# A change to a kernel

A Trainium2 kernel in Tile for eight cores. Each change is traced through the code before it is run; then its result is given, and at the end why.

## The inputs

From the reference program:

~~~python
D_MODEL = 1024
BATCH = 1
SEQ = 512
DEPTH = 2
A_HEADS = 4
A_HEAD_DIM = 256
A_WIDTH = A_HEADS * A_HEAD_DIM
A_CHUNK = 64
CONV_WIDTH = 4
B_GROUPS = 4
B_GROUP_DIM = 256
B_WIDTH = B_GROUPS * B_GROUP_DIM
POOL_WINDOWS = (2, 4, 8, 16)
C_HEADS = 16
C_HEAD_DIM = 64
C_WIDTH = C_HEADS * C_HEAD_DIM
KV_RANK = 256
IDX_HEADS = 4
IDX_DIM = 64
TOP_K_MAX = 256
Q_BLOCK = 128
NUM_BUCKETS = 32
MAX_DISTANCE = 128
EPS = 1e-6
N_EVEN = (DEPTH + 1) // 2
N_ODD = DEPTH // 2
EVEN_SPLITS = (A_WIDTH, A_WIDTH, A_WIDTH, A_WIDTH, A_WIDTH, 2 * A_HEADS, B_WIDTH, B_WIDTH)
EVEN_IN = sum(EVEN_SPLITS)
ODD_SPLITS = (C_WIDTH, KV_RANK, IDX_HEADS * IDX_DIM, IDX_DIM, IDX_HEADS, C_WIDTH)
ODD_IN = sum(ODD_SPLITS)
kernel_name = 'hybrid_mlstm_pool_dsa_gated'
_drawn_inputs = setup_float32
def setup_float32(seed: int = 0) -> dict:
    key = jax.random.key(0)
    ks = jax.random.split(key, 20)
    nrm = jax.random.normal
    f32 = jnp.float32
    b_i = 0.1 * nrm(ks[4], (N_EVEN, A_HEADS), f32)
    b_f = jnp.linspace(3.0, 6.0, A_HEADS, dtype=f32)[None] + 0.1 * nrm(ks[5], (N_EVEN, A_HEADS), f32)
    return {
        'x': nrm(ks[0], (BATCH, SEQ, D_MODEL), f32),
        'e_norm': 1.0 + 0.02 * nrm(ks[1], (N_EVEN, D_MODEL), f32),
        'e_w_in': nrm(ks[2], (N_EVEN, D_MODEL, EVEN_IN), f32) * D_MODEL ** -0.5,
        'e_conv': nrm(ks[3], (N_EVEN, CONV_WIDTH, 2 * A_WIDTH), f32) * CONV_WIDTH ** -0.5,
        'e_b_if': jnp.concatenate([b_i, b_f], axis=-1),
        'e_g_head': 1.0 + 0.02 * nrm(ks[6], (N_EVEN, A_HEADS, A_HEAD_DIM), f32),
        'e_w_pool': nrm(ks[7], (N_EVEN, B_GROUPS, B_GROUP_DIM, B_GROUP_DIM), f32) * B_GROUP_DIM ** -0.5,
        'e_s_pool': 1.0 + 0.02 * nrm(ks[8], (N_EVEN, B_WIDTH), f32),
        'e_w_out': nrm(ks[9], (N_EVEN, A_WIDTH + B_WIDTH, D_MODEL), f32) * (A_WIDTH + B_WIDTH) ** -0.5,
        'o_norm': 1.0 + 0.02 * nrm(ks[10], (N_ODD, D_MODEL), f32),
        'o_w_in': nrm(ks[11], (N_ODD, D_MODEL, ODD_IN), f32) * D_MODEL ** -0.5,
        'o_g_kv': 1.0 + 0.02 * nrm(ks[12], (N_ODD, KV_RANK), f32),
        'o_w_uk': nrm(ks[13], (N_ODD, KV_RANK, C_WIDTH), f32) * KV_RANK ** -0.5,
        'o_w_uv': nrm(ks[14], (N_ODD, KV_RANK, C_WIDTH), f32) * KV_RANK ** -0.5,
        'o_g_q': 1.0 + 0.02 * nrm(ks[15], (N_ODD, C_HEAD_DIM), f32),
        'o_g_k': 1.0 + 0.02 * nrm(ks[16], (N_ODD, C_HEAD_DIM), f32),
        'o_w_out': nrm(ks[17], (N_ODD, C_WIDTH, D_MODEL), f32) * C_WIDTH ** -0.5,
        'rel_bias': 0.5 * nrm(ks[18], (NUM_BUCKETS, C_HEADS), f32),
    }
def setup_float32(seed=0):
    import zlib
    import numpy as np
    out = dict(_drawn_inputs(seed))
    spreads = {}
    factors = {'e_norm': 2.727,
     'e_g_head': 5.667,
     'e_s_pool': 6.663,
     'o_norm': 5.295,
     'o_g_kv': 8.0,
     'o_g_q': 8.0,
     'o_g_k': 8.0}
    for name, (base, spread) in spreads.items():
        noise = np.random.default_rng([zlib.crc32(name.encode()), seed]).standard_normal(out[name].shape)
        drawn = base * np.exp(spread * noise) if base else spread * noise
        out[name] = __import__('jax').numpy.asarray(drawn.astype(out[name].dtype))
    for name, factor in factors.items():
        out[name] = (out[name] * factor).astype(out[name].dtype)
    return out
def setup_inputs():
    return {k: jnp.asarray(v).astype(jnp.bfloat16) for k, v in setup_float32(0).items()}
~~~

## The kernel

This version passes the check below. Parts that the changes do not touch are left out, as marked.

~~~python
import math
from contextlib import ExitStack
import ml_dtypes
import numpy as np
import concourse.bass as bass
from concourse import mybir
from concourse.libnrt import (
    TRN2_NUM_CORES_PER_NODE,
    PhysicalAddress,
    get_dma_mask_from_physical,
    logical_to_physical_core_id,
)
from concourse.kernels.custom_comms.mesh import (
    tile_mesh_allgather_device,
    tile_mesh_alltoall_device,
)
AF = mybir.ActivationFunctionType
ALU = mybir.AluOpType
AX = mybir.AxisListType
F32 = mybir.dt.float32
BF = mybir.dt.bfloat16
FH = mybir.dt.float16
G = [list(range(8))]
EPS = 1e-6
NODE = TRN2_NUM_CORES_PER_NODE
def input_shard_spec():
    return {
        "e_g_head": (None, ("core_a", "core_b"), "hbm"),
        "e_s_pool": (None, ("core_a", "core_b", "hbm")),
        "e_w_pool": (None, ("core_a", "core_b"), None, "hbm"),
    }
def pair_exchange(tc, out, in_):
    with tc.collective(replica_groups=G, shared_outs=[out], sems=2) as cc:
        arrived, passed = cc.sems
        sig = cc.remote_sem_update_broadcast(passed).ins
        for arm in tc.SwitchCoreId([mybir.EngineType.Pool]):
            node = arm.node_id_4 & 1
            me = arm.pa.phys % NODE
            local = next(
                lg for lg in range(NODE)
                if logical_to_physical_core_id(lg, node, trn_type="TRN2") == me
            )
            peer = logical_to_physical_core_id(local ^ 1, node, trn_type="TRN2")
            mask = get_dma_mask_from_physical(me, peer)
            assert bin(mask).count("1") == 16
            pa = PhysicalAddress.from_phys(peer)
            cc.remote_dma_fused([
                bass.RemoteDMATransfer(
                    dma_engine_mask=mask,
                    srcs=[in_],
                    dsts=[bass.Dst(out, rid=pa.rid, pnc=pa.pnc, write_sem=arrived.sem)],
                    alu_op=bass.HOSTGEN_ALU_COPY,
                )
            ])
        cc.wait_inc(arrived, 16, acquire=[out])
        cc.wait_inc(passed, sig.remote_sem_inc(), acquire=[out])
def _tables():
    bf = ml_dtypes.bfloat16
# ... lines 59 to 61 left out
    ii = np.tile(e64, (2, 2))
# ... lines 63 to 68 left out
    blk = np.kron(np.eye(2, dtype=np.float32), np.ones((64, 64), np.float32))
# ... lines 70 to 93 left out
def kernel(tc, ins, outs):
    nc = tc.nc
    V, A, P, T, SY = nc.vector, nc.scalar, nc.gpsimd, nc.tensor, nc.sync
    ds = bass.ds
# ... lines 98 to 104 left out
    ftab = nc.dram_tensor("ftab", [16, 1024], BF)
    vD = nc.dram_tensor("vD", [512, 1024], FH)
    pid = nc.sync.partition_id()
    ENG = {mybir.EngineType.PE, mybir.EngineType.Activation, mybir.EngineType.DVE}
    with ExitStack() as st:
        st.enter_context(tc.manual_schedule(engines=ENG))
        cp = st.enter_context(tc.sbuf_pool(name="cp", bufs=1))
        wout = cp.tile([128, 16, 1024], BF, name="wout")
        owin = cp.tile([128, 8, 2628], BF, name="owin")
        BT = cp.tile([128, 8, 512], BF, name="BT")
        identb = cp.tile([128, 128], BF, name="identb")
        identh = cp.tile([128, 128], FH, name="identh")
        matb = cp.tile([128, 5, 128], BF, name="matb")
        matf = cp.tile([128, 3, 128], F32, name="matf")
        onesf = cp.tile([128, 128], F32, name="onesf")
        onesb = cp.tile([128, 128], BF, name="onesb")
        mhalf = cp.tile([128, 4], F32, name="mhalf")
        pcore = cp.tile([128, 158], F32, name="pcore")
        prm0 = cp.tile([128, 8], F32, name="prm0")
        prm = cp.tile([128, 22], F32, name="prm")
        ctile = cp.tile([128, 256], F32, name="ctile")
        xown = cp.tile([128, 1024], BF, name="xown")
        acc = cp.tile([128, 512], F32, name="acc")
        ydA = cp.tile([128, 8, 130], BF, name="ydA")
        ydB = cp.tile([128, 8, 128], BF, name="ydB")
        identf, tri, iif = matf[:, 0, :], matf[:, 1, :], matf[:, 2, :]
        blk = matb[:, 4, :]
        pp = st.enter_context(tc.psum_pool(name="pp", bufs=1))
        turn_ = [0]
        def ps(shape, dt=F32, b=None):
            if b is None:
                turn_[0] += 1
                b = turn_[0] % 8
            return pp.tile(shape, dt, tag="b%d" % b, name="ps")
        def keep_warm(n, src, b=None):
            p = ps([128, 512], b=b)
            for _ in range(n):
                T.matmul(p[:], lhsT=src[:, 0:128], rhs=src, start=True, stop=True)
        with ExitStack() as s0:
# ... lines 144 to 146 left out
            def big():
                return tp.tile([128, 512], F32, tag="big", name="big")
            prow0 = lp.tile([8, 128], BF, name="prow0")
            prow = lp.tile([22, 128], BF, name="prow")
            xs = lp.tile([128, 4, 1024], BF, name="xs")
            xhi = lp.tile([128, 8, 512], BF, name="xhi")
            xlo = lp.tile([128, 8, 512], BF, name="xlo")
            win = [lp.tile([128, 8, 128], BF, name="win%d" % i) for i in range(6)]
            wv = lp.tile([128, 8, 136], BF, name="wv")
            wp_ = lp.tile([128, 2, 128], BF, name="wp_")
            bif = lp.tile([128, 8], BF, name="bif")
            psrc = lp.tile([128, 4, 512], BF, name="psrc")
            pdst = lp.tile([128, 4, 512], BF, name="pdst")
            usrc = lp.tile([128, 2, 512], BF, name="usrc")
            udst = lp.tile([128, 2, 512], BF, name="udst")
            ysA = lp.tile([128, 8, 130], BF, name="ysA")
            ysB = lp.tile([128, 8, 128], BF, name="ysB")
# ... lines 164 to 168 left out
            ow3 = ins["o_w_in"][0].rearrange("(k p) n -> p k n", p=128)
            def wload(i, base):
                SY.dma_start(out=win[i][:], in_=w3[:, :, ds(base + pid * 128, 128)])
            def after(t, probe):
                P.tensor_copy(out=t, in_=probe)
            SY.dma_start(out=xs[:, 0, :], in_=x3[:, 0, :])
            SY.dma_start(out=identb[:], in_=d_ident[:, :])
            for j in range(1, 4):
                SY.dma_start(out=xs[:, j, :], in_=x3[:, j, :])
            SY.dma_start(out=prow0[:], in_=ins["e_norm"][0].rearrange("(k p) -> k p", p=128))
            SY.dma_start(out=wv[:, :, 128:136], in_=w3[:, :, 5120:5128])
            SY.dma_start(out=wv[:, :, 0:128], in_=w3[:, :, ds(2048 + pid * 128, 128)])
            wload(0, 0)
            SY.dma_start(out=matf[:], in_=d_matf[:, :, :])
            SY.dma_start(out=prow[0:4, :], in_=ins["e_conv"][0][:, ds(pid * 128, 128)])
            SY.dma_start(out=prow[4:8, :], in_=ins["e_conv"][0][:, ds(1024 + pid * 128, 128)])
# ... lines 185 to 197 left out
            oh = lp.tile([32, 1024], BF, name="oh")
            rb = lp.tile([32, 16], BF, name="rb")
# ... lines 200 to 216 left out
            ssx = lp.tile([128, 4], F32, name="ssx")
            rst = lp.tile([128, 4], F32, name="rst")
            def square(j):
                junk = tj.tile([128, 1024], BF, tag="junk", name="junk")
                A.activation(junk[:], xs[:, j, :], AF.Square, accum_out=ssx[:, j:j + 1])
            def vsquare(j):
                junk = tj.tile([128, 1024], BF, tag="junk", name="junk")
                V.tensor_tensor_reduce(out=junk[:], in0=xs[:, j, :], in1=xs[:, j, :], op0=ALU.mult, op1=ALU.add,
                                       scale=1.0, scalar=0.0, accum_out=ssx[:, j:j + 1])
# ... lines 226 to 230 left out
            V.tensor_copy(out=prm0[:], in_=pst[:])
            def xT(k):
                pt = ps([128, 512], BF, 3 + k % 5)
                for j in range(4):
                    T.transpose(pt[:, j * 128:(j + 1) * 128], xs[:, j, k * 128:(k + 1) * 128], identb[:])
                A.activation(xhi[:, k, :], pt[:], AF.Copy, scale=prm0[:, k:k + 1])
                V.scalar_tensor_tensor(out=xlo[:, k, :], in0=pt[:], scalar=prm0[:, k:k + 1], in1=xhi[:, k, :],
                                       op0=ALU.mult, op1=ALU.subtract)
            def projk(p, i, k):
                T.matmul(p[:], lhsT=win[i][:, k, :], rhs=xhi[:, k, :], start=(k == 0), stop=False)
                T.matmul(p[:], lhsT=win[i][:, k, :], rhs=xlo[:, k, :], start=False, stop=(k == 7))
            def proj(i, b):
                p = ps([128, 512], b=b)
                for k in range(8):
                    projk(p, i, k)
                return p
            def diag_of(eng, col, row):
                dg = row.rearrange("p (j f) -> p j f", j=4)
                eng.tensor_tensor(out=dg, in0=identb[:].unsqueeze(1).to_broadcast([128, 4, 128]),
                                  in1=col.unsqueeze(2).to_broadcast([128, 4, 128]), op=ALU.mult)
                return row
            def bcast_mm(dgs, b):
                pb = ps([128, 512], b=b)
                for i, dg in enumerate(dgs):
                    T.matmul(pb[:], lhsT=onesb[:], rhs=dg, start=(i == 0),
                             stop=(i == len(dgs) - 1))
                return pb
            vhi = lp.tile([128, 4, 128], BF, name="vhi")
            vlo = lp.tile([128, 4, 128], BF, name="vlo")
            gat8 = lp.tile([128, 4, 8], F32, name="gat8")
            gat = lp.tile([128, 4, 2], F32, name="gat")
            half = lp.tile([128, 2], F32, name="half")
            rsB = lp.tile([128, 512], F32, name="rsB")
            cbq = lp.tile([128, 520], F32, name="cbq")
            cbk = lp.tile([128, 520], F32, name="cbk")
            ub = lp.tile([128, 520], F32, name="ub")
            sa = lp.tile([128, 520], F32, name="sa")
            sb = lp.tile([128, 520], F32, name="sb")
            c4 = lambda n: lp.tile([128, 4], F32, name=n)
            ab, lf, pre, bcol, acol, mcol, em, den = (
                c4(n) for n in ("ab", "lf", "pre", "bcol", "acol", "mcol", "em", "den"))
            rsh = lp.tile([128, 4], BF, name="rsh")
            rsl = lp.tile([128, 4], BF, name="rsl")
            ach = lp.tile([128, 4], BF, name="ach")
# ... lines 275 to 288 left out
            for k in range(8):
                if k + 4 < 8:
                    xT(k + 4)
# ... lines 292 to 296 left out
                projk(pq, 0, k)
                if k == 5:
# ... lines 299 to 301 left out
                if k == 6:
                    prb = bcast_mm(dgs, 7)
                    A.copy(out=rsB[:], in_=prb[:])
            for jj in range(2):
                V.tensor_tensor(out=gat8[:, 2 * jj:2 * jj + 2, :], in0=pv[jj][:, :, 128:136],
# ... lines 307 to 315 left out
            def evac(p, cb, i):
                V.tensor_tensor(out=cb[:, 8:520], in0=p[:], in1=rsB[:], op=ALU.mult)
                c = big()
                A.activation(c[:], cb[:, 8:520], AF.Copy, scale=prm[:, 4 * i + 3:4 * i + 4])
                return c
            def tap(c, cb, i, j):
                V.scalar_tensor_tensor(out=c[:], in0=cb[:, 5 + j:517 + j], scalar=prm[:, 4 * i + j:4 * i + j + 1],
                                       in1=c[:], op0=ALU.mult, op1=ALU.add)
            def tanh(c):
                th = big()
                A.activation(th[:], c[:], AF.Tanh, scale=0.5)
                return th
            def silu_mul(c, th):
                s2 = big()
                V.scalar_tensor_tensor(out=s2[:], in0=th[:], scalar=1.0, in1=c[:], op0=ALU.add, op1=ALU.mult)
                return s2
            def silu_hi(s2, i):
                A.activation(psrc[:, 2 * i, :], s2[:], AF.Copy, scale=(1.0 if i == 0 else 1.0 / 64))
            def silu_lo(s2, i):
                V.scalar_tensor_tensor(out=psrc[:, 2 * i + 1, :], in0=s2[:], scalar=(1.0 if i == 0 else 1.0 / 64),
                                       in1=psrc[:, 2 * i, :], op0=ALU.mult, op1=ALU.subtract)
# ... lines 337 to 362 left out
            fsb = lp.tile([16, 1024], BF, name="fsb")
# ... lines 364 to 375 left out
            MB = lp.tile([128, 512], F32, name="MB")
# ... lines 377 to 380 left out
            DT = [lp.tile([128, 512 - 128 * j], F32, name="DT%d" % j) for j in range(4)]
            for j in range(4):
                A.activation(DT[j][:], MB[:, j * 128:512], AF.Exp, scale=-1.0, bias=acol[:, j:j + 1])
            pair_exchange(tc, pdst[:], psrc[:])
            for j in range(4):
                P.affine_select(out=DT[j][:, 0:128], in_=DT[j][:, 0:128], pattern=[[1, 128]], compare_op=ALU.is_ge,
                                fill=0.0, base=0, channel_multiplier=-1)
            mbh = lp.tile([1, 512], BF, name="mbh")
# ... lines 389 to 392 left out
            after(owin[0:1, 4, 0:1], pdst[0:1, 0, 0:1])
            SY.dma_start(out=owin[:, 4:8, 0:1024], in_=ow3[:, 4:8, 0:1024])
            def gate_z(p):
                z = big()
                V.tensor_tensor(out=z[:], in0=p[:], in1=rsB[:], op=ALU.mult)
                return z
            def gate_th(z):
                th = big()
                A.activation(th[:], z[:], AF.Tanh, scale=0.5)
                return th
            def gate_s(z, th, name):
                s2 = lp.tile([128, 512], F32, name=name)
                V.scalar_tensor_tensor(out=s2[:], in0=th[:], scalar=1.0, in1=z[:], op0=ALU.add, op1=ALU.mult)
                return s2
# ... lines 407 to 429 left out
            WH, WL = [], []
            for j in range(4):
# ... lines 432 to 442 left out
                wh = lp.tile([128, w], BF, name="wh%d" % j)
                wl = lp.tile([128, w], BF, name="wl%d" % j)
                A.copy(out=wh[:], in_=wf[:, 0:w])
                V.tensor_tensor(out=wl[:], in0=wf[:, 0:w], in1=wh[:], op=ALU.subtract)
                if j == 1:
                    osc = gate_z(po)
                    tho = lp.tile([128, 512], F32, name="tho")
# ... lines 450 to 452 left out
            pY = ps([128, 512], b=0)
# ... lines 454 to 460 left out
            def put_hi(y, dst):
                A.copy(out=dst[:, :, 0:64], in_=y[:].rearrange("p (s f) -> p s f", s=8))
            def put_lo(y, dst):
                yv = y[:].rearrange("p (s f) -> p s f", s=8)
                V.tensor_tensor(out=dst[:, :, 64:128], in0=yv, in1=dst[:, :, 0:64], op=ALU.subtract)
            pM = ps([128, 4], b=1)
            for j in range(4):
                T.matmul(pM[:, j:j + 1], lhsT=mbh[:, j * 128:(j + 1) * 128], rhs=onesb[0:1, 0:1], start=True, stop=True)
            put_hi(yb, ysB)
            pza = proj(5, 2)
            za_ = gate_z(pza)
            put_lo(yb, ysB)
            tile_mesh_alltoall_device(tc, ydB[:], ysB[:], replica_groups=G)
# ... lines 474 to 486 left out
            V.tensor_tensor(out=mcol[:], in0=pM[:], in1=bcol[:], op=ALU.add)
            A.activation(em[:], mcol[:], AF.Exp, scale=-2.0)
            A.activation(den[:], pQ[:], AF.Square)
            V.tensor_tensor(out=den[:], in0=den[:], in1=em[:], op=ALU.max)
            ho = lp.tile([128, 512], F32, name="ho")
            V.scalar_tensor_tensor(out=ho[:], in0=tho[:], scalar=1.0, in1=pN[:], op0=ALU.add, op1=ALU.mult)
            sq = big()
            A.activation(sq[:], ho[:], AF.Square)
# ... lines 495 to 499 left out
            for n in range(2):
                hs = slice(n * 64, (n + 1) * 64)
                cs = slice(n * 512, (n + 1) * 512)
                T.matmul(pb[hs, :], lhsT=matb[:, 3, 0:64], rhs=xown[:, cs], start=True, stop=False)
            def outb(rs):
                for r in rs:
                    for b in range(2):
                        for n in range(2):
                            T.matmul(pb[n * 64:(n + 1) * 64, :], lhsT=ydB[:, r, b * 64:(b + 1) * 64],
                                     rhs=wout[:, 8 + r, n * 512:(n + 1) * 512], start=False, stop=(r == 7 and b == 1))
            outb(range(3))
# ... lines 511 to 517 left out
            outb(range(3, 8))
            A.copy(out=acc[:], in_=pb[:])
            P.tensor_copy(out=identh[:], in_=identb[:])
            io = lp.tile([128, 256], F32, name="io")
# ... lines 522 to 526 left out
        with ExitStack() as s1:
            lp = s1.enter_context(tc.sbuf_pool(name="mp", bufs=1))
            tp = s1.enter_context(tc.sbuf_pool(name="mt", bufs=2))
            wuk = lp.tile([128, 2, 1024], BF, name="wuk")
            wuv = lp.tile([128, 2, 1024], BF, name="wuv")
            wo = lp.tile([128, 8, 1024], BF, name="wo")
            after(wuk[0:1, 0, 0:1], ydA[0:1, 0, 0:1])
            SY.dma_start(out=wuk[:], in_=ins["o_w_uk"][0].rearrange("(k p) n -> p k n", p=128))
            SY.dma_start(out=wuv[:], in_=ins["o_w_uv"][0].rearrange("(k p) n -> p k n", p=128))
# ... lines 536 to 540 left out
            epsc = lp.tile([128, 1], F32, name="epsc")
            V.memset(epsc[:], EPS)
            qbd = lp.tile([128, 8, 128], FH, name="qbd")
            P.memset(qbd[:], 0.0)
            g2 = lp.tile([128, 1], F32, name="g2")
            P.tensor_tensor(out=g2[:], in0=prm[:, 18:19], in1=prm[:, 19:20], op=ALU.mult)
            P.tensor_scalar(out=g2[:], in0=g2[:], scalar1=-0.125, scalar2=None, op0=ALU.mult)
            xf = lp.tile([128, 4, 2, 64], F32, name="xf")
            xn = lp.tile([128, 4, 2, 128], BF, name="xn")
            xnh = lp.tile([128, 4, 2, 64], FH, name="xnh")
            ss1 = lp.tile([128, 1], F32, name="ss1")
            rs1 = lp.tile([128, 1], F32, name="rs1")
            with ExitStack() as s2:
# ... lines 554 to 556 left out
                hsc = lp.tile([128, 4], F32, name="hsc")
# ... lines 558 to 569 left out
                junk = tp.tile([128, 512], F32, tag="junk", name="junk")
# ... lines 571 to 595 left out
                def qi_pair(m):
                    for k in range(8):
                        T.matmul(pQI[:, m, :, :].rearrange("p a f -> p (a f)"),
                                 lhsT=owin[:, (k % 2) * 4 + k // 2, 1280 + m * 128:1408 + m * 128],
                                 rhs=xn[:, k // 2, k % 2, :], start=(k == 0), stop=(k == 7))
                qi_pair(0)
                dgr = lp.tile([64, 64], F32, name="dgr")
                V.tensor_scalar(out=dgr[:], in0=identf[0:64, 0:64], scalar1=rs1[0:64, :], scalar2=None, op0=ALU.mult)
                kir = lp.tile([128, 2, 64], F32, name="kir")
                V.tensor_scalar(out=kir[:], in0=pKI[:, 0:64].unsqueeze(1).to_broadcast([128, 2, 64]), scalar1=rs1[:],
                                scalar2=None, op0=ALU.mult)
                wir = lp.tile([128, 4], F32, name="wir")
# ... lines 608 to 613 left out
                kis_s = lp.tile([128, 128], BF, name="kis_s")
                V.tensor_copy(out=kis_s[:, 0:64], in_=pk[:])
                V.tensor_tensor(out=kis_s[:, 64:128], in0=pk[:], in1=kis_s[:, 0:64], op=ALU.subtract)
                kiG = lp.tile([128, 8, 128], BF, name="kiG")
                tile_mesh_allgather_device(tc, kiG[:], kis_s[:], "R p f -> S p R f", replica_groups=G)
                after(owin[0:1, 0, 1604:1605], kiG[0:1, 0, 0:1])
                SY.dma_start(out=owin[:, :, 1604:2628], in_=ow3[:, :, 1604:2628])
                pW = ps([128, 4])
                T.matmul(pW[:], lhsT=iif, rhs=wir[:], start=True, stop=True)
                qlo = lp.tile([128, 2, 64], F32, name="qlo")
# ... lines 624 to 628 left out
                qiT = lp.tile([128, 2, 2, 64], BF, name="qiT")
# ... lines 630 to 633 left out
                wid = lp.tile([128, 4], F32, name="wid")
                V.tensor_copy(out=wid[:], in_=pW[:])
                def colproj(base, m):
                    p = ps([128, m, 64])
                    for i in range(m):
                        for k in range(8):
                            T.matmul(p[:, i, :], lhsT=owin[:, k, base + i * 128:base + (i + 1) * 128], rhs=xnh[:, k % 4, k // 4, :],
                                     start=(k == 0), stop=(k == 7))
                    return p
                def rnorm(p, ones, m, width, name):
                    sq_ = tp.tile([128, m, 64], BF, tag="sq%d" % m, name="sq")
                    A.activation(sq_[:], p[:], AF.Square)
                    s = ps([128, 512 if m == 8 else 64])
                    if m == 8:
                        T.matmul(s[:], lhsT=ones, rhs=sq_[:].rearrange("p a f -> p (a f)"), start=True, stop=True)
                    else:
                        for i in range(m):
                            T.matmul(s[:], lhsT=ones, rhs=sq_[:, i, :], start=(i == 0), stop=(i == m - 1))
                    r = lp.tile([128, 512 if m == 8 else 64], F32, name=name)
                    A.activation(r[:], s[:], AF.Ln, scale=1.0 / width, bias=epsc[:])
                    A.activation(r[:], r[:], AF.Exp, scale=-0.5)
                    return r
                pC = colproj(1024, 2)
                sc = lp.tile([128, 256], F32, name="sc")
                for h in range(4):
# ... lines 659 to 663 left out
                    r = tp.tile([128, 256], F32, tag="ri", name="ri")
# ... lines 665 to 667 left out
                ckT = lp.tile([128, 2, 64], FH, name="ckT")
                ckf = lp.tile([128, 2, 64], F32, name="ckf")
                for i in range(2):
                    A.activation(ckf[:, i, :], pC[:, i, :], AF.Copy, scale=prm[:, 20 + i:21 + i])
                rc = rnorm(pC, onesb[:], 2, 256, "rc")
                P.tensor_tensor(out=ckT[:], in0=ckf[:], in1=rc[:].unsqueeze(1).to_broadcast([128, 2, 64]), op=ALU.mult)
                pK = ps([128, 8, 64])
# ... lines 675 to 678 left out
                kf = lp.tile([128, 8, 64], F32, name="kf")
                A.copy(out=kf[:], in_=pK[:])
                rk = rnorm(pK, blk, 8, 64, "rk")
                vsend = lp.tile([64, 1024], FH, name="vsend")
                for n in range(2):
                    p = ps([64, 512])
                    for i in range(2):
                        T.matmul(p[:], lhsT=ckT[:, i, :], rhs=wuv[:, i, n * 512:(n + 1) * 512], start=(i == 0),
                                 stop=(i == 1))
                    A.copy(out=vsend[:, n * 512:(n + 1) * 512], in_=p[:])
                ksend = lp.tile([128, 512], FH, name="ksend")
                P.tensor_tensor(out=ksend[:], in0=kf[:].rearrange("p a f -> p (a f)"), in1=rk[:], op=ALU.mult)
                kG = lp.tile([128, 8, 512], FH, name="kG")
                with tc.collective(replica_groups=G, shared_outs=[kG[:], vD[:, :]], sems=2) as cc:
                    i2 = cc.remote_dma_broadcast_einops(vD[:, :], vsend[:], remote_sem=cc.sems[1], repeat="R p f -> S (R p) f")
                    i1 = cc.remote_dma_broadcast_einops(kG[:], ksend[:], remote_sem=cc.sems[0], repeat="R p f -> S p R f")
                    cc.wait_inc(cc.sems[1], i2, acquire=[vD[:, :]])
                    cc.wait_inc(cc.sems[0], i1, acquire=[kG[:]])
                vS = lp.tile([128, 4, 1024], FH, name="vS")
                SY.dma_start(out=vS[:], in_=vD[:, :].rearrange("(j p) f -> p j f", p=128))
                after(wo[0:1, 0, 0:1], kG[0:1, 0, 0:1])
                SY.dma_start(out=wo[:], in_=ins["o_w_out"][0].rearrange("(k p) n -> p k n", p=128))
                pQ = colproj(0, 8)
                qf = lp.tile([128, 8, 64], F32, name="qf")
                A.activation(qf[:], pQ[:], AF.Copy, scale=g2[:])
                rq = rnorm(pQ, blk, 8, 64, "rq")
# ... lines 705 to 708 left out
                pZ = colproj(1604, 8)
                zt = lp.tile([128, 8, 64], F32, name="zt")
                zs = lp.tile([128, 8, 64], F32, name="zs")
                A.activation(zs[:], pZ[:], AF.Copy, scale=0.5)
                A.activation(zt[:], pZ[:], AF.Tanh, scale=0.5)
                szT = lp.tile([128, 8, 64], F32, name="szT")
                P.tensor_tensor(out=szT[:], in0=zt[:], in1=zs[:], op=ALU.mult)
                P.tensor_tensor(out=szT[:], in0=szT[:], in1=zs[:], op=ALU.add)
                lst = lp.tile([128, 128], F32, name="lst")
                wk = [lp.tile([128, 256], F32, name="wk%d" % i) for i in range(2)]
# ... lines 719 to 726 left out
                lb = lp.tile([128, 128], F32, name="lb")
                th = lp.tile([128, 1], F32, name="th")
# ... lines 729 to 733 left out
                mb = lp.tile([128, 256], BF, name="mb")
                V.tensor_scalar(out=mb[:], in0=sc[:], scalar1=th[:], scalar2=1e30, op0=ALU.is_lt, op1=ALU.mult)
            base = turn_[0] + 1
            bank = lambda i, shape: pp.tile(shape, F32, tag="b%d" % ((base + i) % 8), name="pa")
            oz = lp.tile([128, 8, 64], BF, name="oz")
            pF = [bank(0, [128, 512]), bank(4, [128, 512])]
            LT, PE_, DG = {}, {}, {}
            def logits(i):
                LT[i] = bank(1 + i % 3, [128, 512])
                T.matmul(LT[i][:], lhsT=qbd[:, i, :], rhs=kG[:, :, i * 64:(i + 1) * 64], start=True, stop=False)
                T.matmul(LT[i][:], lhsT=matb[:, 0, :], rhs=BT[:, i, :], start=False, stop=(i >= 2))
            def mask(i):
                T.matmul(LT[i][:, 0:256], lhsT=matb[:, 1, :], rhs=mb[:], start=False, stop=False)
                T.matmul(LT[i][:, 256:512], lhsT=matb[:, 2, :], rhs=mb[:], start=False, stop=True)
            NM, SM, PT, ST, PO = {}, {}, {}, {}, {}
            LM = {}
            mbs = lp.tile([128, 512], BF, name="mbs")
            def rmax(i):
                NM[i] = tp.tile([128, 1], F32, tag="nm", bufs=4, name="nm")
                if i < 2:
                    V.tensor_reduce(out=NM[i][:], in_=LT[i][:], axis=AX.X, op=ALU.min)
                else:
                    LM[i] = tp.tile([128, 512], F32, tag="lm", bufs=3, name="lm")
                    V.tensor_tensor_reduce(out=LM[i][:], in0=LT[i][:], in1=mbs[:], op0=ALU.add, op1=ALU.min,
                                           scale=1.0, scalar=3e38, accum_out=NM[i][:])
            def expo(i):
                PE_[i] = tp.tile([128, 512], FH, tag="pe", bufs=3, name="pe")
                SM[i] = tp.tile([128, 1], F32, tag="sm", bufs=4, name="sm")
                A.activation(PE_[i][:], (LT if i < 2 else LM)[i][:], AF.Exp, scale=-1.0,
                             bias=NM[i][:], accum_out=SM[i][:])
            def diag(i):
                V.reciprocal(out=SM[i][:], in_=SM[i][:])
                DG[i] = tp.tile([128, 128], FH, tag="dg", bufs=3, name="dg")
                P.tensor_scalar(out=DG[i][:], in0=identh[:], scalar1=SM[i][:], scalar2=None, op0=ALU.mult)
            def turn(i):
                PT[i] = bank(5 + i % 2, [128, 4, 128])
                for j in range(4):
                    T.matmul(PT[i][:, j, :], lhsT=PE_[i][:, j * 128:(j + 1) * 128], rhs=DG[i][:], start=True, stop=True)
            def copy(i):
                ST[i] = tp.tile([128, 4, 128], FH, tag="sT", name="sT")
                if i in (2, 5):
                    V.tensor_copy(out=ST[i][:], in_=PT[i][:])
                else:
                    A.copy(out=ST[i][:], in_=PT[i][:])
            def values(i):
                PO[i] = bank(7, [128, 128])
                for j in range(4):
                    T.matmul(PO[i][:], lhsT=vS[:, j, i * 128:(i + 1) * 128], rhs=ST[i][:, j, :], start=(j == 0),
                             stop=(j == 3))
            def gated(i):
                for a in range(2):
                    h_ = slice(a * 64, a * 64 + 64)
                    V.tensor_tensor(out=oz[h_, i, :], in0=PO[i][h_, h_], in1=szT[h_, i, :], op=ALU.mult)
            def project(i):
                for n in range(2):
                    T.matmul(pF[n][n * 64:(n + 1) * 64, :], lhsT=oz[:, i, :], rhs=wo[:, i, n * 512:(n + 1) * 512],
                             start=False, stop=(i == 7))
# ... lines 791 to 795 left out
            for i in range(8):
# ... lines 797 to 807 left out
            for s in range(10):
# ... lines 809 to 812 left out
                if s < 8:
                    turn(s)
                    copy(s)
# ... lines 816 to 819 left out
                if 1 <= s < 9:
                    values(s - 1)
                    gated(s - 1)
                if 2 <= s:
                    project(s - 2)
            fin = [lp.tile([128, 512], BF, name="fin%d" % n) for n in range(2)]
            fG = [lp.tile([128, 8, 512], BF, name="fG")] * 2
# ... lines 827 to 829 left out
            with tc.collective(replica_groups=G, shared_outs=[fG[0][hs[0]], fG[1][hs[1]]], sems=2) as cc:
                inc = [cc.remote_dma_broadcast_einops(fG[n][hs[n]], fin[n][hs[n]], remote_sem=cc.sems[n],
                                                      repeat="R p f -> S p R f") for n in range(2)]
                for n in range(2):
                    cc.wait_inc(cc.sems[n], inc[n], acquire=[fG[n][hs[n]]])
            for n in range(2):
                (SY if n else A).dma_start(
# ... lines 837 to 839 left out
~~~

## The check

Each version is built for the chip and then run in the instruction-level simulator with its race detector on. The run must end, and the outputs must be finite and agree with the reference within bounds. A version can fail by a data race, a semaphore race, a deadlock, NaN or inf, wrong values, a read of memory that it has not written, or a refusal by the build. The simulator fills memory that was never written with NaN and refuses most reads of bytes that still belong to an earlier tile. Tile gives a tile its slot at its first write; tiles of one tag take their slots in the order in which the code first writes them, while other ready work may be reordered; a deadlock over slots is found when the kernel is built.

## Change 1, to the kernel above

~~~diff
--- before.py
+++ after.py
@@ -125,6 +125,7 @@
         ctile = cp.tile([128, 256], F32, name="ctile")
         xown = cp.tile([128, 1024], BF, name="xown")
         acc = cp.tile([128, 512], F32, name="acc")
+        xs = cp.tile([128, 4, 1024], BF, name="xs")
         ydA = cp.tile([128, 8, 130], BF, name="ydA")
         ydB = cp.tile([128, 8, 128], BF, name="ydB")
         identf, tri, iif = matf[:, 0, :], matf[:, 1, :], matf[:, 2, :]
@@ -148,7 +149,6 @@
                 return tp.tile([128, 512], F32, tag="big", name="big")
             prow0 = lp.tile([8, 128], BF, name="prow0")
             prow = lp.tile([22, 128], BF, name="prow")
-            xs = lp.tile([128, 4, 1024], BF, name="xs")
             xhi = lp.tile([128, 8, 512], BF, name="xhi")
             xlo = lp.tile([128, 8, 512], BF, name="xlo")
             win = [lp.tile([128, 8, 128], BF, name="win%d" % i) for i in range(6)]
@@ -176,9 +176,9 @@
             for j in range(1, 4):
                 SY.dma_start(out=xs[:, j, :], in_=x3[:, j, :])
             SY.dma_start(out=prow0[:], in_=ins["e_norm"][0].rearrange("(k p) -> k p", p=128))
+            wload(0, 0)
+            SY.dma_start(out=wv[:, :, 0:128], in_=w3[:, :, ds(2048 + pid * 128, 128)])
             SY.dma_start(out=wv[:, :, 128:136], in_=w3[:, :, 5120:5128])
-            SY.dma_start(out=wv[:, :, 0:128], in_=w3[:, :, ds(2048 + pid * 128, 128)])
-            wload(0, 0)
             SY.dma_start(out=matf[:], in_=d_matf[:, :, :])
             SY.dma_start(out=prow[0:4, :], in_=ins["e_conv"][0][:, ds(pid * 128, 128)])
             SY.dma_start(out=prow[4:8, :], in_=ins["e_conv"][0][:, ds(1024 + pid * 128, 128)])
@@ -286,15 +286,18 @@
                     dgs = [diag_of(P, rsh[:], usrc[:, 0, :]), diag_of(P, rsl[:], usrc[:, 1, :])]
             pv = [ps([128, 2, 136], b=b) for b in range(2)]
             pq = ps([128, 512], b=2)
-            for k in range(8):
-                if k + 4 < 8:
-                    xT(k + 4)
+            def v_k(k):
                 for j in range(4):
                     T.matmul(pv[j // 2][:, j % 2, :], lhsT=xhi[:, k, j * 128:(j + 1) * 128], rhs=wv[:, k, :],
                              start=(k == 0 and j % 2 == 0), stop=False)
                     T.matmul(pv[j // 2][:, j % 2, :], lhsT=xlo[:, k, j * 128:(j + 1) * 128], rhs=wv[:, k, :],
                              start=False, stop=(k == 7 and j % 2 == 1))
+            for k in range(8):
+                if k + 4 < 8:
+                    xT(k + 4)
                 projk(pq, 0, k)
+                if k >= 2:
+                    v_k(k - 2)
                 if k == 5:
                     pst = ps([128, 22], BF, 6)
                     T.transpose(pst[:], prow[:, :], identb[0:22, 0:22])
@@ -302,6 +305,8 @@
                 if k == 6:
                     prb = bcast_mm(dgs, 7)
                     A.copy(out=rsB[:], in_=prb[:])
+            v_k(6)
+            v_k(7)
             for jj in range(2):
                 V.tensor_tensor(out=gat8[:, 2 * jj:2 * jj + 2, :], in0=pv[jj][:, :, 128:136],
                                 in1=rst[:, 2 * jj:2 * jj + 2].unsqueeze(2).to_broadcast([128, 2, 8]), op=ALU.mult)
@@ -392,6 +397,10 @@
             po = proj(4, 3)
             after(owin[0:1, 4, 0:1], pdst[0:1, 0, 0:1])
             SY.dma_start(out=owin[:, 4:8, 0:1024], in_=ow3[:, 4:8, 0:1024])
+            wuk, wuv = xs[:, 0:2, :], xs[:, 2:4, :]
+            for t, w in ((wuk, "o_w_uk"), (wuv, "o_w_uv")):
+                after(t[0:1, 0, 0:1], pdst[0:1, 0, 0:1])
+                SY.dma_start(out=t, in_=ins[w][0].rearrange("(k p) n -> p k n", p=128))
             def gate_z(p):
                 z = big()
                 V.tensor_tensor(out=z[:], in0=p[:], in1=rsB[:], op=ALU.mult)
@@ -450,6 +459,12 @@
                     A.activation(tho[:], osc[:], AF.Tanh, scale=0.5)
                 WH.append(wh)
                 WL.append(wl)
+            pM = ps([128, 4], b=1)
+            for j in range(4):
+                T.matmul(pM[:, j:j + 1], lhsT=mbh[:, j * 128:(j + 1) * 128], rhs=onesb[0:1, 0:1], start=True, stop=True)
+            V.tensor_tensor(out=mcol[:], in0=pM[:], in1=bcol[:], op=ALU.add)
+            A.activation(em[:], mcol[:], AF.Exp, scale=-2.0)
+            pza = proj(5, 2)
             pY = ps([128, 512], b=0)
             n = 0
             for i, src in enumerate((usrc, udst)):
@@ -463,11 +478,7 @@
             def put_lo(y, dst):
                 yv = y[:].rearrange("p (s f) -> p s f", s=8)
                 V.tensor_tensor(out=dst[:, :, 64:128], in0=yv, in1=dst[:, :, 0:64], op=ALU.subtract)
-            pM = ps([128, 4], b=1)
-            for j in range(4):
-                T.matmul(pM[:, j:j + 1], lhsT=mbh[:, j * 128:(j + 1) * 128], rhs=onesb[0:1, 0:1], start=True, stop=True)
             put_hi(yb, ysB)
-            pza = proj(5, 2)
             za_ = gate_z(pza)
             put_lo(yb, ysB)
             tile_mesh_alltoall_device(tc, ydB[:], ysB[:], replica_groups=G)
@@ -484,12 +495,10 @@
                     T.matmul(pN[:, 128 * j:512], lhsT=vv[:, j, :], rhs=ww[j][:], start=(n == 0), stop=(n == 11))
                     n += 1
             sza = gate_s(za_, gate_th(za_), "sza")
-            V.tensor_tensor(out=mcol[:], in0=pM[:], in1=bcol[:], op=ALU.add)
-            A.activation(em[:], mcol[:], AF.Exp, scale=-2.0)
             A.activation(den[:], pQ[:], AF.Square)
-            V.tensor_tensor(out=den[:], in0=den[:], in1=em[:], op=ALU.max)
             ho = lp.tile([128, 512], F32, name="ho")
             V.scalar_tensor_tensor(out=ho[:], in0=tho[:], scalar=1.0, in1=pN[:], op0=ALU.add, op1=ALU.mult)
+            V.tensor_tensor(out=den[:], in0=den[:], in1=em[:], op=ALU.max)
             sq = big()
             A.activation(sq[:], ho[:], AF.Square)
             ya = big()
@@ -507,7 +516,7 @@
                         for n in range(2):
                             T.matmul(pb[n * 64:(n + 1) * 64, :], lhsT=ydB[:, r, b * 64:(b + 1) * 64],
                                      rhs=wout[:, 8 + r, n * 512:(n + 1) * 512], start=False, stop=(r == 7 and b == 1))
-            outb(range(3))
+            outb(range(1))
             pR = ps([128, 4], b=5)
             for j in range(4):
                 T.matmul(pR[:, j:j + 1], lhsT=sq[:, j * 128:(j + 1) * 128], rhs=onesf[:, 0:1], start=True, stop=True)
@@ -515,7 +524,7 @@
                                    in0=den[:].unsqueeze(2).to_broadcast([128, 4, 2]), scalar=4 * EPS * 128,
                                    in1=pR[:].unsqueeze(2).to_broadcast([128, 4, 2]), op0=ALU.mult, op1=ALU.add)
             tile_mesh_alltoall_device(tc, ydA[:].bitcast(mybir.dt.uint16), ysA[:].bitcast(mybir.dt.uint16), replica_groups=G)
-            outb(range(3, 8))
+            outb(range(1, 8))
             A.copy(out=acc[:], in_=pb[:])
             P.tensor_copy(out=identh[:], in_=identb[:])
             io = lp.tile([128, 256], F32, name="io")
@@ -527,17 +536,14 @@
         with ExitStack() as s1:
             lp = s1.enter_context(tc.sbuf_pool(name="mp", bufs=1))
             tp = s1.enter_context(tc.sbuf_pool(name="mt", bufs=2))
-            wuk = lp.tile([128, 2, 1024], BF, name="wuk")
-            wuv = lp.tile([128, 2, 1024], BF, name="wuv")
             wo = lp.tile([128, 8, 1024], BF, name="wo")
-            after(wuk[0:1, 0, 0:1], ydA[0:1, 0, 0:1])
-            SY.dma_start(out=wuk[:], in_=ins["o_w_uk"][0].rearrange("(k p) n -> p k n", p=128))
-            SY.dma_start(out=wuv[:], in_=ins["o_w_uv"][0].rearrange("(k p) n -> p k n", p=128))
             after(BT[0:1, 0, 0:1], ydA[0:1, 0, 0:1])
             after(BT[64:65, 0, 0:1], ydA[64:65, 0, 0:1])
             for hh in range(2):
                 src = bass.AP(ftab, hh * 1024 + 448 - 64 * pid, [[1, 64], [2048, 8], [1, 512]])
                 SY.dma_start(out=BT[hh * 64:(hh + 1) * 64, :, :], in_=src)
+            after(owin[0:1, 0, 1604:1605], ydA[0:1, 0, 0:1])
+            SY.dma_start(out=owin[:, :, 1604:2628], in_=ow3[:, :, 1604:2628])
             epsc = lp.tile([128, 1], F32, name="epsc")
             V.memset(epsc[:], EPS)
             qbd = lp.tile([128, 8, 128], FH, name="qbd")
@@ -616,8 +622,8 @@
                 V.tensor_tensor(out=kis_s[:, 64:128], in0=pk[:], in1=kis_s[:, 0:64], op=ALU.subtract)
                 kiG = lp.tile([128, 8, 128], BF, name="kiG")
                 tile_mesh_allgather_device(tc, kiG[:], kis_s[:], "R p f -> S p R f", replica_groups=G)
-                after(owin[0:1, 0, 1604:1605], kiG[0:1, 0, 0:1])
-                SY.dma_start(out=owin[:, :, 1604:2628], in_=ow3[:, :, 1604:2628])
+                after(wo[0:1, 0, 0:1], kiG[0:1, 0, 0:1])
+                SY.dma_start(out=wo[:], in_=ins["o_w_out"][0].rearrange("(k p) n -> p k n", p=128))
                 pW = ps([128, 4])
                 T.matmul(pW[:], lhsT=iif, rhs=wir[:], start=True, stop=True)
                 qlo = lp.tile([128, 2, 64], F32, name="qlo")
@@ -640,7 +646,7 @@
                             T.matmul(p[:, i, :], lhsT=owin[:, k, base + i * 128:base + (i + 1) * 128], rhs=xnh[:, k % 4, k // 4, :],
                                      start=(k == 0), stop=(k == 7))
                     return p
-                def rnorm(p, ones, m, width, name):
+                def rnorm_sum(p, ones, m):
                     sq_ = tp.tile([128, m, 64], BF, tag="sq%d" % m, name="sq")
                     A.activation(sq_[:], p[:], AF.Square)
                     s = ps([128, 512 if m == 8 else 64])
@@ -649,11 +655,17 @@
                     else:
                         for i in range(m):
                             T.matmul(s[:], lhsT=ones, rhs=sq_[:, i, :], start=(i == 0), stop=(i == m - 1))
-                    r = lp.tile([128, 512 if m == 8 else 64], F32, name=name)
+                    return s
+                def rnorm_rest(s, width, name):
+                    r = lp.tile([128, s.shape[1]], F32, name=name)
                     A.activation(r[:], s[:], AF.Ln, scale=1.0 / width, bias=epsc[:])
                     A.activation(r[:], r[:], AF.Exp, scale=-0.5)
                     return r
                 pC = colproj(1024, 2)
+                ckT = lp.tile([128, 2, 64], FH, name="ckT")
+                ckf = lp.tile([128, 2, 64], F32, name="ckf")
+                for i in range(2):
+                    A.activation(ckf[:, i, :], pC[:, i, :], AF.Copy, scale=prm[:, 20 + i:21 + i])
                 sc = lp.tile([128, 256], F32, name="sc")
                 for h in range(4):
                     p = ps([128, 256])
@@ -665,48 +677,46 @@
                     A.activation(r[:], p[:], AF.Relu)
                     V.scalar_tensor_tensor(out=sc[:], in0=r[:], scalar=wid[:, h:h + 1],
                                            in1=(ctile[:] if h == 0 else sc[:]), op0=ALU.mult, op1=ALU.add)
-                ckT = lp.tile([128, 2, 64], FH, name="ckT")
-                ckf = lp.tile([128, 2, 64], F32, name="ckf")
-                for i in range(2):
-                    A.activation(ckf[:, i, :], pC[:, i, :], AF.Copy, scale=prm[:, 20 + i:21 + i])
-                rc = rnorm(pC, onesb[:], 2, 256, "rc")
+                sC = rnorm_sum(pC, onesb[:], 2)
+                rc = rnorm_rest(sC, 256, "rc")
                 P.tensor_tensor(out=ckT[:], in0=ckf[:], in1=rc[:].unsqueeze(1).to_broadcast([128, 2, 64]), op=ALU.mult)
+                pQ = colproj(0, 8)
                 pK = ps([128, 8, 64])
                 for m in range(8):
                     for i in range(2):
                         T.matmul(pK[:, m, :], lhsT=wuk[:, i, m * 128:(m + 1) * 128], rhs=ckT[:, i, :], start=(i == 0),
                                  stop=(i == 1))
+                sQ = rnorm_sum(pQ, blk, 8)
+                qf = lp.tile([128, 8, 64], F32, name="qf")
+                A.activation(qf[:], pQ[:], AF.Copy, scale=g2[:])
+                pV = [ps([64, 512]) for _ in range(2)]
+                for n in range(2):
+                    for i in range(2):
+                        T.matmul(pV[n][:], lhsT=ckT[:, i, :], rhs=wuv[:, i, n * 512:(n + 1) * 512], start=(i == 0),
+                                 stop=(i == 1))
+                sK = rnorm_sum(pK, blk, 8)
                 kf = lp.tile([128, 8, 64], F32, name="kf")
                 A.copy(out=kf[:], in_=pK[:])
-                rk = rnorm(pK, blk, 8, 64, "rk")
+                pZ = colproj(1604, 8)
+                rk = rnorm_rest(sK, 64, "rk")
+                ksend = lp.tile([128, 512], FH, name="ksend")
+                P.tensor_tensor(out=ksend[:], in0=kf[:].rearrange("p a f -> p (a f)"), in1=rk[:], op=ALU.mult)
                 vsend = lp.tile([64, 1024], FH, name="vsend")
                 for n in range(2):
-                    p = ps([64, 512])
-                    for i in range(2):
-                        T.matmul(p[:], lhsT=ckT[:, i, :], rhs=wuv[:, i, n * 512:(n + 1) * 512], start=(i == 0),
-                                 stop=(i == 1))
-                    A.copy(out=vsend[:, n * 512:(n + 1) * 512], in_=p[:])
-                ksend = lp.tile([128, 512], FH, name="ksend")
-                P.tensor_tensor(out=ksend[:], in0=kf[:].rearrange("p a f -> p (a f)"), in1=rk[:], op=ALU.mult)
+                    A.copy(out=vsend[:, n * 512:(n + 1) * 512], in_=pV[n][:])
                 kG = lp.tile([128, 8, 512], FH, name="kG")
                 with tc.collective(replica_groups=G, shared_outs=[kG[:], vD[:, :]], sems=2) as cc:
+                    i1 = cc.remote_dma_broadcast_einops(kG[:], ksend[:], remote_sem=cc.sems[0], repeat="R p f -> S p R f")
                     i2 = cc.remote_dma_broadcast_einops(vD[:, :], vsend[:], remote_sem=cc.sems[1], repeat="R p f -> S (R p) f")
-                    i1 = cc.remote_dma_broadcast_einops(kG[:], ksend[:], remote_sem=cc.sems[0], repeat="R p f -> S p R f")
+                    cc.wait_inc(cc.sems[0], i1, acquire=[kG[:]])
                     cc.wait_inc(cc.sems[1], i2, acquire=[vD[:, :]])
-                    cc.wait_inc(cc.sems[0], i1, acquire=[kG[:]])
                 vS = lp.tile([128, 4, 1024], FH, name="vS")
                 SY.dma_start(out=vS[:], in_=vD[:, :].rearrange("(j p) f -> p j f", p=128))
-                after(wo[0:1, 0, 0:1], kG[0:1, 0, 0:1])
-                SY.dma_start(out=wo[:], in_=ins["o_w_out"][0].rearrange("(k p) n -> p k n", p=128))
-                pQ = colproj(0, 8)
-                qf = lp.tile([128, 8, 64], F32, name="qf")
-                A.activation(qf[:], pQ[:], AF.Copy, scale=g2[:])
-                rq = rnorm(pQ, blk, 8, 64, "rq")
+                rq = rnorm_rest(sQ, 64, "rq")
                 rq3 = rq[:].rearrange("p (a f) -> p a f", a=8)
                 for a in range(2):
                     h_ = slice(a * 64, a * 64 + 64)
                     P.tensor_tensor(out=qbd[h_, :, a * 64:a * 64 + 64], in0=qf[h_, :, :], in1=rq3[h_, :, :], op=ALU.mult)
-                pZ = colproj(1604, 8)
                 zt = lp.tile([128, 8, 64], F32, name="zt")
                 zs = lp.tile([128, 8, 64], F32, name="zs")
                 A.activation(zs[:], pZ[:], AF.Copy, scale=0.5)
@@ -757,14 +767,14 @@
                     V.tensor_tensor_reduce(out=LM[i][:], in0=LT[i][:], in1=mbs[:], op0=ALU.add, op1=ALU.min,
                                            scale=1.0, scalar=3e38, accum_out=NM[i][:])
             def expo(i):
-                PE_[i] = tp.tile([128, 512], FH, tag="pe", bufs=3, name="pe")
+                PE_[i] = tp.tile([128, 512], FH, tag="pe", bufs=4, name="pe")
                 SM[i] = tp.tile([128, 1], F32, tag="sm", bufs=4, name="sm")
                 A.activation(PE_[i][:], (LT if i < 2 else LM)[i][:], AF.Exp, scale=-1.0,
                              bias=NM[i][:], accum_out=SM[i][:])
             def diag(i):
                 V.reciprocal(out=SM[i][:], in_=SM[i][:])
                 DG[i] = tp.tile([128, 128], FH, tag="dg", bufs=3, name="dg")
-                P.tensor_scalar(out=DG[i][:], in0=identh[:], scalar1=SM[i][:], scalar2=None, op0=ALU.mult)
+                (P if i < 6 else V).tensor_scalar(out=DG[i][:], in0=identh[:], scalar1=SM[i][:], scalar2=None, op0=ALU.mult)
             def turn(i):
                 PT[i] = bank(5 + i % 2, [128, 4, 128])
                 for j in range(4):
@@ -793,7 +803,8 @@
             for i in range(3):
                 logits(i)
             pw = bank(6, [128, 512])
-            for i in range(8):
+            T.matmul(pw[:, 0:16], lhsT=identb[:], rhs=lst[:, 80:88].bitcast(BF), start=True, stop=True)
+            for i in range(9):
                 T.matmul(pw[:], lhsT=identb[:], rhs=wout[:, 0, 0:512], start=True, stop=True)
             mask(0)
             LT["m"] = bank(7, [128, 512])
@@ -805,23 +816,24 @@
             expo(0)
             rmax(1)
             diag(0)
-            for s in range(10):
+            for s in range(11):
                 if s + 2 < 8:
                     rmax(s + 2)
                 if s + 1 < 8:
                     expo(s + 1)
                 if s < 8:
                     turn(s)
-                    copy(s)
+                if 1 <= s < 9:
+                    copy(s - 1)
                 if s + 1 < 8:
                     diag(s + 1)
                 if s + 3 < 8:
                     logits(s + 3)
-                if 1 <= s < 9:
-                    values(s - 1)
-                    gated(s - 1)
-                if 2 <= s:
-                    project(s - 2)
+                if 2 <= s < 10:
+                    values(s - 2)
+                    gated(s - 2)
+                if 3 <= s:
+                    project(s - 3)
             fin = [lp.tile([128, 512], BF, name="fin%d" % n) for n in range(2)]
             fG = [lp.tile([128, 8, 512], BF, name="fG")] * 2
             hs = [slice(n * 64, (n + 1) * 64) for n in range(2)]
~~~

### Trace

1. Hunks in order.
- `xs` (8 KiB a partition) moves from the s0 pool to `cp`.
- Loads of `win[0]` and `wv` are reordered.
- `v_k` lags `projk` by two trips (banks 0, 1; `pq` bank 2).
- `wuk`, `wuv` become halves of `xs`, loaded in s0.
- `pM` (b1), `mcol`, `em`, `pza` (b2) move ahead of `pY`; the `den` max follows `ho`.
- `outb` splits 1+7 instead of 3+5.
- `owin[:, :, 1604:2628]` loads after `ydA`, `wo` after `kiG`.
- `rnorm` is cut in two; `pQ`, `pK`, `pV`, `pZ` and the sends are reordered.
- Tag `pe` gets 4 buffers; `diag` for i of 6 and 7 goes to V.
- A matmul on `lst[:, 80:88].bitcast(BF)` is added into `pw`, and the warm loop grows to 9.
- The last loop runs 11 trips with `copy`, `values`, `project` one trip later.

2. Space. `cp` gains 8192 bytes and the s0 pool loses 8192. In s1, `wuk` and `wuv` free 4096 each. The net growth there is one `pe` buffer, 512 x 2 = 1024 bytes. The full total cannot be formed from the printed lines.

3. Does `v_k` read before its data? Trip 2 runs `v_k(0)`, trip 7 runs `v_k(5)`, then `v_k(6)` and `v_k(7)` follow. `xhi` slice k is written by `xT(k)` no later than trip k-4. The clear at `k == 0 and j % 2 == 0` is still first in banks 0 and 1; j=1 finds clear bits and overwrites. `xT(4..7)` uses banks 7, 3, 4, 5, so it touches neither `pv` nor `pq`. The stop at k=7 precedes `gat8`.

4. Can the weight load overwrite `xs` too early? `after(t[0:1, 0, 0:1], pdst[0:1, 0, 0:1])` writes inside `xs` on Pool, and then the DMA overwrites each half. The readers `square`, `vsquare` and `xT` come earlier in code, and Tile orders write-after-read per tile. The tile lives in `cp`, so it survives s0. Shapes: `xs[:, 0:2, :]` is [128, 2, 1024], equal to the old `wuk`. The loop also rebinds `w`; the `WH` loop's own assignment to it is among left-out lines.

5. Does moving `pM` and `pza` make a bank cycle? `pM` in b1 is read by `mcol` at once. `pza` in b2 is read by `za_ = gate_z(pza)` after `pY` in b0. The printed lines give neither bank another use in between. `mbh` and `bcol` come from earlier code. `den` is squared, `ho` is formed, then the max reads `em`, written long before; no engine waits backwards.

6. `outb(range(1))` and `outb(range(1, 8))` cover r = 0..7 once, all start=False after the `xown` matmuls, with the stop at r=7. This closes.

7. Are columns 1604 and up of `owin` read before the load? `qi_pair` ends at 1408 + 128 = 1536, and `colproj(1604, 8)` covers 1604..2627, later in code than the DMA. `wo` is first read in `project`, after its new DMA.

8. PSUM turns, with `pC` as 0: scores 1 to 4, `sC` 5, `pQ` 6, `pK` 7, `sQ` 0, `pV` 1 and 2, `sK` 3, `pZ` 4. `sQ` replaces `pC`, whose last reader is the Square in `rnorm_sum`. `pV` and `sK` replace score tiles consumed by the Relu. `pZ` replaces the fourth score tile. There are thirteen turns before and after, so `base` is unchanged. Tag `sq8` is used twice with two slots. `s.shape[1]` gives 64 or 512, as the old expression did.

9. Do the sends share a count? `i1` belongs to `sems[0]` and `kG`, `i2` to `sems[1]` and `vD`; each wait names its own. Swapping both pairs merges no count. `ksend` and `vsend` are complete before their sends by tracked dependencies.

10. Last loop. At s=0, `turn(0)` fills bank 5 and no copy runs. At s=1, `turn(1)` fills bank 6, then `copy(0)` empties bank 5. At s=4, `turn(4)` takes bank 5 after `copy(2)` ran at s=3; `copy(3)` takes the `sT` slot of `ST[1]`, read by `values(1)` at s=3. At s=8 `copy(7)` runs, at s=9 `values(7)`, at s=10 `project(7)` with its stop. `PO` is drained by `gated` before the next `values`. Four `pe` slots and three `dg` slots hold. The V `tensor_scalar` on SBUF, with an fp32 [128, 1] scalar, is a form V already runs.

11. What does the new matmul read? `rhs=lst[:, 80:88].bitcast(BF)` takes eight fp32 words per partition as sixteen bf16 numbers, and `pw[:, 0:16]` matches in shape. The lines filling `lst` are partly left out; its name, its 128 columns and the `th` that follows point to sorted scores out of `sc`. An fp32 high half is a sane bf16. The low half is sixteen mantissa bits, of which bits 14 to 7 act as an exponent.

12. Can those bits all be one? `sc` sums four products of `r` and `wid` in fp32, so low bits are close to uniform on unmasked rows. The chance is 1/256 per word. A core whose queries see every key has 128 x 8 = 1024 words, about four hits, and (255/256)^1024 is under 2 percent for none. A core of mostly masked rows may hold constants instead.

13. Where does such a value go? The matmul with `identb` multiplies it by 1 on one row and by 0 on the others; 0 times inf or NaN is NaN, so a hit fills its whole column of `pw`. The next matmul has start=True over all 512 columns and overwrites it. Printed lines show no reader of `pw`, so outputs would stay finite. Yet a non-finite value has arisen on the way, in a matmul operand and result. The passing code sends `ysA` as `bitcast(mybir.dt.uint16)`, which keeps packed bit patterns from being taken as bf16 there. This line does the opposite.

14. Weighing. Schedules, banks, slots and semaphores close. The one fault met is the bf16 reading of fp32 low halves, near certain on late cores by count. It harms no output, so the doubt is whether a non-finite value in a discarded PSUM tile is caught. The forecast is a NaN or inf on the way at the first matmul into `pw`.

Verdict before the run: it produces NaN or inf (chance of passing: 40 in 100).

### Result

The version produced NaN or inf.

~~~text
concourse.bass_interp.WorkerFailure: Worker process crashed during simulation: 2 (exit code 1), 3 (exit code 1), 4 (exit code 1), 5 (exit code 1), 7 (exit code 1), 8 (exit code 1)
Worker 2 raised bass_rust.NonfiniteError: lst_2226 has 2 nan elements, 0.09765625%
(The other workers' errors are in this exception's `raised`, and on stderr.)
~~~

## Trying a fix

Steps 11 to 13 found it. NonfiniteError names lst_2226: 2 nan elements, 0.09765625%, so of 128 x 16 = 2048, the size of lst[:, 80:88].bitcast(BF) on worker 2. The repair reads those words as F32, keeping the matmul's dependency on lst.

~~~diff
--- before.py
+++ after.py
@@ -804,5 +804,5 @@
                 logits(i)
             pw = bank(6, [128, 512])
-            T.matmul(pw[:, 0:16], lhsT=identb[:], rhs=lst[:, 80:88].bitcast(BF), start=True, stop=True)
+            T.matmul(pw[:, 0:8], lhsT=identf, rhs=lst[:, 80:88], start=True, stop=True)
             for i in range(9):
                 T.matmul(pw[:], lhsT=identb[:], rhs=wout[:, 0, 0:512], start=True, stop=True)
~~~

Read as fp32, the scores and any large mask constants are likely finite, and identf times them leaves finite sums. Both operands are F32, as in the matmul of iif and wir, and eight columns match pw[:, 0:8]. No tile or byte is added, and the wait on lst stays. The risk is an infinite entry in lst, or a fault in the last loop or the final sends that the early stop hid; both look small. Chance of passing: 89 in 100.

The patched version passed the check.

The passing run confirms that reading `lst[:, 80:88]` as F32 removes the message and that no further fault was hidden behind the stop; the patched version was not run on a chip. The patch cures the fault, since those words are no longer taken as bf16. It keeps the matmul's wait on `lst` and gives up only the bf16 form and the width of 16 columns. That the scores were "likely finite" leaned on left-out lines.

## Why change 1 failed

The upper half of an fp32 word is a sane bf16; the lower half is leftover mantissa bits and can encode inf or NaN. That follows from the two formats, and the simulator raises the error on the operand, whatever becomes of the product. Before the change no printed matmul read `lst`: in the printed lines `pw` was fed only from `identb` and `wout`, both true bf16 tiles.

The next matmul into `pw` overwrites all 512 columns, as the Trainium skill's PSUM page states for a first matmul of a group, and no printed line reads `pw`. By that rule a chip would discard the NaN; in this run it is the checker that objects.

The trace in hindsight. Steps 11 to 13 decided it: the fp32 scores read as bf16, the odds per word, and a discarded result. Recounted: 128 x 8 = 1024 words at 1/256 gives four expected hits, and (255/256)^1024 is about 1.8 percent; worker 2 had two NaN elements. Thirteen turns stand on both sides of step 8.

Step 11 rested on left-out lines for what fills `lst`. Step 12's "close to uniform" low bits were an assumption, and its remark on masked rows a guess. The result settles step 14's doubt: the checker does reject a non-finite operand feeding a throwaway tile. The trace named no second fault, and the patched version's run showed none. Whether the chip behaves as argued was not run.

To carry over. When a matmul, a warm-up or ordering one included, bitcasts fp32 data to bf16, work out what the low halves encode: they can be NaN or inf, and the checker inspects the operand even where the product is thrown away.
